# A change to a kernel

A Trainium2 kernel in raw Bass. Each change is traced through the code before it is run; then its result is given, and at the end why.

## The inputs

From the reference program:

~~~python
D_MODEL = 1024
BATCH = 1
SEQ = 256
DEPTH = 2
EPS = 1e-6
ROPE_THETA = 500000.0
Q_BLOCK = 128
D_FF = 2816
NEG_BIG = -1e30
FORCE_SCORE = 1e9
A_HEADS = 6
A_Q_RANK = 192
A_KV_RANK = 128
A_NOPE = 64
A_ROPE = 32
A_V = 64
B_HEADS = 6
B_KV_GROUPS = 2
B_HPG = B_HEADS // B_KV_GROUPS
B_DH = 64
B_ROT = B_DH // 4
CMP_LEN = 32
CMP_STRIDE = 16
SLC_LEN = 64
SLC_TOPN = 16
WINDOW = 512
C_HEADS = 4
C_DH = 32
C_ROT = C_DH // 4
MIX_WIDTH = A_HEADS * A_V + B_HEADS * B_DH + C_HEADS * 2 * C_DH
A_COLS = A_Q_RANK + A_KV_RANK + A_ROPE
B_COLS = B_HEADS * B_DH + 6 * B_KV_GROUPS * B_DH + 3 * B_HEADS
C_COLS = 3 * C_HEADS * 2 * C_DH
IN_COLS = A_COLS + B_COLS + C_COLS
DEPTH_2 = 1
D_MIX = 2 * D_MODEL
D_SSD = D_MIX // 2
D_SC = D_MIX - D_SSD
SSD_HEADDIM = 64
SSD_HEADS = D_SSD // SSD_HEADDIM
SSD_GROUPS = 4
SSD_HPG = SSD_HEADS // SSD_GROUPS
SSD_STATE = 128
SSD_CONV = 4
D_XBC = D_SSD + 2 * SSD_GROUPS * SSD_STATE
CHUNK = 128
SC_GROUPS = 16
SC_CONV = 3
N_META = 16
TOP_K = 2
def setup_inputs(seed=0):
    out = dict(first_inputs(seed))
    for name, value in second_inputs(seed + 1).items():
        if name != "x":
            out[name + "_2"] = value
    return out
def setup_inputs(seed=0):
    import zlib
    import numpy as np
    out = dict(_drawn_inputs(seed))
    spreads = {}
    factors = {'mla_q_norm': 6.252,
     'mla_kv_norm': 6.299,
     'nsa_pe_k': 5.56,
     'diff_sub_norm': 3.485,
     'ssd_conv_b_2': 2.965,
     'ssd_norm_2': 3.706,
     'sc_norm_2': 3.328,
     'norm_ffn_2': 3.145,
     'router_group_b_2': 4.363,
     'router_expert_b_2': 4.185,
     'norm_final_2': 2.833}
    for name, (base, spread) in spreads.items():
        noise = np.random.default_rng([zlib.crc32(name.encode()), seed]).standard_normal(out[name].shape)
        drawn = base * np.exp(spread * noise) if base else spread * noise
        out[name] = jnp.asarray(drawn.astype(out[name].dtype))
    for name, factor in factors.items():
        out[name] = (out[name] * factor).astype(out[name].dtype)
    return out
~~~

## The kernel

This version passes the check below. Parts that the changes do not touch are left out, as marked.

~~~python
from contextlib import ExitStack
import numpy as np
import concourse.bass as bass
from concourse import mybir
F32 = mybir.dt.float32
F32R = mybir.dt.float32r
BF16 = mybir.dt.bfloat16
I32 = mybir.dt.int32
ALU = mybir.AluOpType
ACT = mybir.ActivationFunctionType
AX = mybir.AxisListType.X
P = 128
D = 1024
KT = D // P
T = 256
META = 16
TT = T + META
# ... lines 18 to 119 left out
def build(nc, a, out):
    ctx = ExitStack()
    with ctx:
# ... lines 123 to 131 left out
        UH = sb("UH", [P, KT, TT], F32R)
# ... lines 133 to 160 left out
        psum = ctx.enter_context(nc.psum_tensor("psum", [P, 8, 512], F32))
# ... lines 162 to 343 left out
        SEQ = slice(META, TT)
        CASTS = ((id_b, K_ID), (tri_b, K_TRI), (one_b, K_ONE), (maskT_b, K_MASKT))
        def late_norm_pool(pool, i):
            def fold(dst, src):
                pool.tensor_tensor(TMP[:, dst, SEQ], TMP[:, dst, SEQ], TMP[:, src, SEQ], ALU.add)
# ... lines 349 to 353 left out
            pool.tensor_tensor(TMP[:, 0:2, SEQ], TMP[:, 0:2, SEQ], TMP[:, 4:6, SEQ], ALU.add).then_inc(summed, 1)
        def late_norm_pe(pe, i):
            pe.wait_ge(consts_in, 32)
            pe.wait_ge(summed, i + 1)
            for k in range(2):
                mm = pe.matmul(psum[:, 6, SEQ], K[:, K_ONE], TMP[:, k, SEQ], start=(k == 0), stop=(k == 1))
            mm.then_inc(stat, 1)
        def late_norm_act(act, i, gain, free=None, unit=None):
            if free is not None:
                act.wait_ge(unit_used, free)
            for j in range(4):
                act.wait_ge(x_ready, 4 * i + (j + 1))
                for k in (2 * j, 2 * j + 1):
                    ins = act.activation(UH[:, k, SEQ], X[:, k, SEQ], ACT.Copy, scale=gain(k))
# ... lines 368 to 370 left out
            for half in range(2):
                k = slice(4 * half, 4 * half + 4)
                act.activation(TMP[:, k, SEQ], X[:, k, SEQ], ACT.Square).then_inc(squares, 1)
        def late_std_act(act, i):
            act.wait_ge(stat, i + 1)
            act.activation(STD[:, SEQ], psum[:, 6, SEQ], ACT.Sqrt, scale=1.0 / D, bias=eps[:, :]).then_inc(std, 1)
        def late_low(dve, i, j, gain):
            dve.wait_ge(u_high, 4 * i + (j + 1))
            for k in (2 * j, 2 * j + 1):
                ins = dve.scalar_tensor_tensor(out=UL[:, k, SEQ], in0=X[:, k, SEQ], scalar=gain(k), in1=UH[:, k, SEQ].bitcast(F32),
                                               op0=ALU.mult, op1=ALU.subtract)
            ins.then_inc(u_low, 1)
        def late_rstd(dve, i):
            dve.wait_ge(std, i + 1)
            dve.reciprocal(RSTD[:, SEQ], STD[:, SEQ])
# ... lines 386 to 388 left out
        RSTD2 = RSTD[:, SEQ].unsqueeze(1).to_broadcast([P, 2, T])
# ... lines 390 to 411 left out
        def mlp_pe(pe, f, i, g, c0):
            def projection(bank, g_, c, first, norm=False):
                s = c % 3
                unit_ready(pe, g_, c)
                for m in range(2):
                    if norm and m:
                        late_norm_pe(pe, i)
                    for k in range(KT):
# ... lines 420 to 422 left out
                        mm = mm3(pe, psum[:, bank, m * T:(m + 1) * T], high[s][:, w], low[s][:, w],
                                 UH[:, k, SEQ], UL[:, k, SEQ], start=(m == 0 and k == 0), stop=(k == KT - 1))
# ... lines 425 to 542 left out
        def mlp_residual(dve, f, g, c, i=None, gain=None):
            for j in range(4):
# ... lines 545 to 548 left out
                dve.scalar_tensor_tensor(out=X[:, 2 * j:2 * j + 2, SEQ], in0=two(psum[:, j, :]), scalar=0.5,
                                         in1=X[:, 2 * j:2 * j + 2, SEQ], op0=ALU.mult, op1=ALU.add).then_inc(x_ready, 1)
# ... lines 551 to 671 left out
        def mixer_pe(pe, l, g, i):
            def half_unit(j, m):
                s = (C1 + j) % 3
                for k in range(KT):
# ... lines 676 to 678 left out
                    mm = mm3(pe, psum[:, PROJ_BANK[j], m * T:(m + 1) * T], high[s][:, w], low[s][:, w],
                             UH[:, k, SEQ], UL[:, k, SEQ], start=(m == 0 and k == 0), stop=(k == KT - 1))
# ... lines 681 to 748 left out
            def out_part(k, ds_):
                u, m = OUT_OF[k]
                s = (C2 + u) % 3
                for d in ds_:
                    w = slice(m * D + d * P, m * D + d * P + P)
                    mm = mm3(pe, psum[:, d // 2, (d % 2) * T:(d % 2 + 1) * T], high[s][:, w], low[s][:, w],
                             UH[:, k, SEQ], UL[:, k, SEQ], start=(k == 0 and d % 2 == 0), stop=True)
# ... lines 756 to 936 left out
        def mixer_act(act, l, g):
# ... lines 938 to 952 left out
            def feature_high(k):
                act.wait_ge(PM.sem, PM.at(f"ot{k}", l))
                act.activation(UH[:, k, SEQ], psum[:, O_BANK, T:2 * T], ACT.Copy).then_inc(AM.sem, AM.inc(f"high{k}"))
            def out_high(mark, ready, k0, n, bank):
                act.wait_ge(PM.sem, PM.at(ready, l))
                act.activation(UH[:, k0:k0 + n, SEQ], psum[:, bank, 0:n * T].rearrange("p (k t) -> p k t", k=n), ACT.Copy)\
# ... lines 959 to 1072 left out
        def mixer_dve(dve, l, g, i):
# ... lines 1074 to 1138 left out
            def feature_low(k):
                dve.wait_ge(AM.sem, AM.at(f"high{k}", l))
                dve.tensor_tensor(UL[:, k, SEQ], psum[:, O_BANK, T:2 * T], UH[:, k, SEQ].bitcast(F32), ALU.subtract)\
                   .then_inc(DM.sem, DM.inc(f"low{k}"))
            def out_low(mark, ready, k0, n, bank):
                dve.wait_ge(AM.sem, AM.at(ready, l))
                dve.tensor_tensor(UL[:, k0:k0 + n, SEQ], psum[:, bank, 0:n * T].rearrange("p (k t) -> p k t", k=n),
                                  UH[:, k0:k0 + n, SEQ].bitcast(F32), ALU.subtract).then_inc(DM.sem, DM.inc(mark))
# ... lines 1147 to 1311 left out
            for j in range(4):
# ... lines 1313 to 1316 left out
                dve.tensor_tensor(X[:, 2 * j:2 * j + 2, SEQ], two(psum[:, j, :]), X[:, 2 * j:2 * j + 2, SEQ], ALU.add)\
# ... lines 1318 to 1414 left out
        def hybrid_pe(pe):
            def z_unit(c):
# ... lines 1417 to 1419 left out
                for n in range(2):
                    t = slice(META + n * P, META + n * P + P)
                    for kk in range(4):
# ... lines 1423 to 1427 left out
                        pe.matmul(dst, UH[:, k, t], high[s][:, w], start=(k == 0), stop=False, skip_group_check=True)
                        pe.matmul(dst, UL[:, k, t], high[s][:, w], start=False, stop=False, skip_group_check=True)
                        mm = pe.matmul(dst, UH[:, k, t], low[s][:, w], start=False, stop=(k == KT - 1), skip_group_check=True)
# ... lines 1431 to 1433 left out
            for k in range(KT):
                mm = pe.matmul(psum[:, 6, 0:T], GFE[:, k:k + 1].to_broadcast([P, P]), TMP[:, k, SEQ], start=(k == 0), stop=(k == KT - 1))
            mm.then_inc(QM.sem, QM.inc("stat"))
            pe.wait_ge(BM.sem, BM.at("m_n"))
            for k in range(KT):
                mm = pe.transpose(psum[:, 4, k * META:k * META + META], METAN[0:META, k * P:k * P + P], K[0:META, 0:META])
# ... lines 1440 to 1447 left out
            for n in range(2):
                mm = pe.matmul(psum[:, 7, n:n + 1], RSTD[0:1, META + n * P:META + n * P + P], K[0:1, K_ONE][:, 0:1],
# ... lines 1450 to 1585 left out
            for i in range(12):
# ... lines 1587 to 1602 left out
                for m in range(2):
                    for k in range(KT):
                        w = slice(k * 256 + m * P, k * 256 + m * P + P)
                        if kind == 2:
                            mm = mm3(pe, psum[:, pair, m * T:(m + 1) * T], high[s][:, w], low[s][:, w], UNH[:, k, SEQ], UNL[:, k, SEQ],
# ... lines 1608 to 1614 left out
            def to_tokens(k):
                pe.wait_ge(residual, k // 2 + 1)
                for n in range(2):
                    mm = pe.transpose(psum[:, 4 + 2 * n + k // 4, (k % 4) * P:(k % 4) * P + P],
                                      X[:, k, META + n * P:META + n * P + P], K[:, K_ID])
                if k == 3:
                    mm.then_inc(QM.sem, QM.inc("x_t0"))
                mm = pe.matmul(psum[0:20, 0, 0:T], WRG[:, k, :], X[:, k, SEQ], start=(k == 0), stop=(k == KT - 1))
                if k == KT - 1:
                    mm.then_inc(QM.sem, QM.inc("x_t1"))
            for u in range(8):
# ... lines 1626 to 1635 left out
                for d in range(KT):
                    for a_ in range(2):
                        k = 2 * r + a_
                        xh, xl = (UH[:, k, SEQ], UL[:, k, SEQ]) if k < 8 else (YH[:, k - 8, :], YL[:, k - 8, :])
# ... lines 1640 to 1652 left out
        def hybrid_act(act):
# ... lines 1654 to 1665 left out
            act.activation(YTOK[0:META, :], METAN[0:META, :], ACT.Square, accum_out=MSS[0:META, 0:1])
            act.drain()
            act.activation(MSS[0:META, 1:2], MSS[0:META, 0:1], ACT.Sqrt, scale=1.0 / D, bias=eps[0:META, :]).then_inc(BM.sem, BM.inc("m_std"))
            act.activation(WDTH[:, :, :], WDT[:, :, :], ACT.Copy).then_inc(BM.sem, BM.inc("wdt_h"))
            act.wait_ge(QM.sem, QM.at("stat"))
            act.activation(STD[:, SEQ], psum[:, 6, 0:T], ACT.Sqrt, scale=1.0 / D, bias=eps2[:, :]).then_inc(BM.sem, BM.inc("std"))
            act.wait_ge(EM.sem, EM.at("m_r"))
            act.activation(METAN[0:META, :], METAN[0:META, :], ACT.Copy, scale=MSS[0:META, 2:3]).then_inc(BM.sem, BM.inc("m_n"))
# ... lines 1674 to 1682 left out
            for k in range(KT):
                ins = act.activation(X[:, k, SEQ], X[:, k, SEQ], ACT.Copy, scale=GC[:, 48 + k:49 + k])
# ... lines 1685 to 1733 left out
            def y_high(n):
                act.wait_ge(QM.sem, QM.at(f"f{n}"))
                c0, w = CHUNKS[n]
                for b in range(2):
                    ins = act.activation(UH[:, 4 * b:4 * b + 4, c0:c0 + w],
# ... lines 1739 to 1822 left out
        def hybrid_dve(dve):
            dve.memset(DTX[:, :, :], 0.0)
            dve.wait_ge(BM.sem, BM.at("m_std"))
            dve.reciprocal(MSS[0:META, 2:3], MSS[0:META, 1:2]).then_inc(EM.sem, EM.inc("m_r"))
# ... lines 1827 to 1829 left out
            dve.reciprocal(RSTD[:, SEQ], STD[:, SEQ]).then_inc(EM.sem, EM.inc("rs"))
            dve.wait_ge(QM.sem, QM.at("meta_t"))
            dve.tensor_tensor(UN[:, :, 0:META], psum[:, 4, 0:P].rearrange("p (k t) -> p k t", k=KT),
                              GC[:, 56:64].unsqueeze(2).to_broadcast([P, KT, META]), ALU.mult)
            dve.drain()
            split_low(dve, G2, 2)
            for half in range(2):
                for k in range(4 * half, 4 * half + 4):
                    ins = dve.scalar_tensor_tensor(out=UN[:, k, SEQ], in0=X[:, k, SEQ], scalar=GG[:, k:k + 1], in1=RSTD[:, SEQ],
# ... lines 1839 to 1911 left out
            def y_low_of(n):
                dve.wait_ge(BM.sem, BM.at(f"uhy{n}"))
                c0, w = CHUNKS[n]
                for b in range(2):
                    ins = dve.tensor_tensor(UL[:, 4 * b:4 * b + 4, c0:c0 + w], psum[:, FEAT_B[b], :].rearrange("p (k t) -> p k t", k=4),
                                            UH[:, 4 * b:4 * b + 4, c0:c0 + w].bitcast(F32), ALU.subtract)
# ... lines 1918 to 1933 left out
            for i in range(12):
# ... lines 1935 to 1956 left out
                else:
                    dve.wait_ge(unit_used, used(G2, c))
                    dve.tensor_tensor(YSC[:, 2 * j:2 * j + 2, :], CV[:, :, SEQ], two(psum[:, pair, :]), ALU.mult).then_inc(EM.sem, EM.inc(f"sc{j}"))
# ... lines 1960 to 2019 left out
            for j in range(4):
# ... lines 2021 to 2024 left out
                dve.tensor_tensor(X[:, 2 * j:2 * j + 2, SEQ], two(psum[:, j, :]), X[:, 2 * j:2 * j + 2, SEQ], ALU.add).then_inc(residual, 1)
        def hybrid_pool(pool):
            pool.wait_ge(squares, 2 * N6 + 1)
            pool.tensor_tensor(FOLD[:, 0:2, :], TMP[:, 0:2, SEQ], TMP[:, 2:4, SEQ], ALU.add)
            pool.wait_ge(squares, 2 * N6 + 2)
            pool.tensor_tensor(FOLD[:, 2:4, :], TMP[:, 4:6, SEQ], TMP[:, 6:8, SEQ], ALU.add)
# ... lines 2031 to 2034 left out
            pool.tensor_tensor(X[:, :, SEQ], X[:, :, SEQ], H[:, 0:1, 0:T].to_broadcast([P, KT, T]), ALU.mult).then_inc(HM.sem, HM.inc("res"))
# ... lines 2036 to 2087 left out
        h_trans = sem("expert_h_transposed")
        selected = sem("expert_selected")
        gathered = sem("expert_gathered")
        ug_high = sem("expert_ug_high")
        ug_low = sem("expert_ug_low")
        w_gathered = sem("expert_w_gathered")
        y_high = sem("expert_y_high")
        y_low = sem("expert_y_low")
        scattered = sem("expert_scattered")
        added = sem("expert_added")
        final_sq = sem("final_squares")
        G_B, U_B, Y_B, T_B, W_B = 0, 1, 2, 4, 7
        GATHER_B = (5, 6)
        SCATTER_B = (2, 5)
        h_flat = H[:, :, :].rearrange("p m t -> p (m t)")[:, 0:DE]
        sg_flat = SG[:, :, :].rearrange("p m t -> p (m t)")[:, 0:DE]
        hh4 = HH[:, :, :].rearrange("p m t -> p (m t)")[:, 0:DE].rearrange("p (m s) -> p m s", m=4)
        hl4 = HL[:, :, :].rearrange("p m t -> p (m t)")[:, 0:DE].rearrange("p (m s) -> p m s", m=4)
        def halves(ap):
            return ap.rearrange("p (b f) -> p b f", b=2)
        def unit_of(j, kind, u):
            if kind < 2:
                return (4 if j else 0) + 6 * max(j - 1, 0) + 2 * kind + u
            return (8 + 6 * j if j < 3 else 22) + u
        def expert_order():
            for j in range(PER_GROUP):
                for kind in (0, 1):
                    for u in range(2):
                        yield j, kind, u
                if j:
                    yield j - 1, 2, 0
                    yield j - 1, 2, 1
            yield PER_GROUP - 1, 2, 0
            yield PER_GROUP - 1, 2, 1
        assert [unit_of(*x) for x in expert_order()] == list(range(PASS_UNITS))
        assert PASS_UNITS % RAWS == 0 and PASS_UNITS % SPLITS == 0
        def expert_high(act, q, g, e, free=None):
            act.wait_ge(raw_loaded[(e + 3) % RAWS], 48 * q + 16 * (e // RAWS + 1))
            act.wait_ge(unit_used, 3 * g + (EU + e) if free is None else free)
            act.activation(high_x[e % SPLITS][:, :], raw_x[(e + 3) % RAWS][:, :], ACT.Copy).then_inc(unit_high, 1)
        def expert_low(dve, g, e):
            dve.wait_ge(unit_high, 3 * g + (EU + e + 1))
            dve.tensor_tensor(low_x[e % SPLITS][:, :], raw_x[(e + 3) % RAWS][:, :], high_x[e % SPLITS][:, :].bitcast(F32),
                              ALU.subtract).then_inc(unit_low, 1)
        def expert_load(sp, group, j, kind, u):
            e = unit_of(j, kind, u)
            s = (e + 3) % RAWS
            if kind < 2:
                w = a[("expert_w_gate_2", "expert_w_up_2")[kind]]
                row = group * (PER_GROUP * D) + (j * D + u * 512)
                dst, src = raw_x[s][:, :].rearrange("p (k f) -> p k f", k=4), w[bass.ds(row, 512), :]
            else:
                row = group * (PER_GROUP * DE) + (j * DE + u * 256)
                dst, src = raw_x[s][:, :].rearrange("p (k f) -> p k f", k=2), a["expert_w_down_2"][bass.ds(row, 256), :]
            sp.dma_start(dst, src.rearrange("(k p) f -> p k f", p=P)).then_inc(raw_loaded[s], 16)
        def first_loads_sp(sp):
            sp.wait_ge(ssd_over, 1)
            sp.dma_start(GAINF[:, :], a["norm_ffn_2_row"].to_broadcast([P, D])).then_inc(gains_in, 16)
            sp.dma_start(GAINL[:, :], a["norm_final_2"].to_broadcast([P, D])).then_inc(gains_in, 16)
            for unit in list(expert_order())[0:5]:
                expert_load(sp, 0, *unit)
        def expert_sp(sp):
            order = list(expert_order())
            def load_some(q, group, units):
                g = G2 + q * (PASS_UNITS // 3)
                for unit in units:
                    sp.wait_ge(unit_low, 3 * g + (EU + unit_of(*unit) - RAWS + 4))
                    expert_load(sp, group, *unit)
            for e, c in ((5, EU - 2), (6, EU - 1), (7, EU - 1)):
                sp.wait_ge(unit_low, 3 * G2 + c + 4)
                expert_load(sp, 0, *order[e])
            with sp.Fori(0, GROUPS - 1) as q:
                load_some(q, q, order[RAWS:])
                load_some(q + 1, q + 1, order[:RAWS])
            load_some(GROUPS - 1, GROUPS - 1, order[RAWS:])
            sp.wait_ge(EM.sem, EM.at("plan"))
            extra = sp.value_load(PLAN[0:1, 0:1], min_val=0, max_val=1)
            group = sp.value_load(PLAN[0:1, 1:2], min_val=0, max_val=3)
            load_some(GROUPS, group, order[:AHEAD])
            with sp.If(extra > 0):
# ... lines 2168 to 2177 stand in the diff
            pe.matmul(psum[:, 2, 4:8], tri_b[:, :], OH[:, 1, :], start=False, stop=True, skip_group_check=True)
# ... lines 2179 to 2184 stand in the diff
                mm = pe.matmul(psum[:, 3, n * P:n * P + P], POS0[:, n:n + 1].to_broadcast([P, P]), K[:, K_ID],
                               start=(n == 0), stop=True, skip_group_check=True)
            mm.then_inc(QM.sem, QM.inc("position_b"))
        def router_act(act):
            act.wait_ge(QM.sem, QM.at("x_t0"))
            for n in range(2):
                ins = act.activation(XTK[:, n, 0:512], psum[:, 4 + 2 * n, :], ACT.Copy)
            ins.then_inc(BM.sem, BM.inc("xt0"))
            for n in range(2):
                act.activation((sg_flat, h_flat)[n], psum[:, 4 + 2 * n, :], ACT.Square, accum_out=SS[:, n, 0:1])
            expert_high(act, 0, G2, 0, used(G2, EU - 2))
            act.wait_ge(QM.sem, QM.at("x_t1"))
            for n in range(2):
                ins = act.activation((hh4, hl4)[n].rearrange("p m s -> p (m s)"), psum[:, 5 + 2 * n, :], ACT.Square, accum_out=SS[:, n, 1:2])
            ins.then_inc(BM.sem, BM.inc("ss"))
            act.wait_ge(EM.sem, EM.at("ss_sum"))
            act.activation(RS[:, 2:4], RS[:, 0:2], ACT.Sqrt, scale=1.0 / D, bias=eps[:, :]).then_inc(BM.sem, BM.inc("u_std"))
            for n in range(2):
                ins = act.activation(XTK[:, n, 512:D], psum[:, 5 + 2 * n, :], ACT.Copy)
            ins.then_inc(BM.sem, BM.inc("xt1"))
            expert_high(act, 0, G2, 1, used(G2, EU - 1))
            act.wait_ge(EM.sem, EM.at("g_sub"))
            act.activation(RT[:, :, 24:28], RT[:, :, 24:28], ACT.Exp).then_inc(BM.sem, BM.inc("g_exp"))
            evacuate_act(act, 0)
            expert_high(act, 0, G2, 2)
            act.wait_ge(EM.sem, EM.at("t_sub"))
            act.activation(RT[:, :, 84:85], RT[:, :, 84:85], ACT.Exp).then_inc(BM.sem, BM.inc("t_exp"))
        def router_dve(dve):
            def c(n, m=None):
                return RT[:, :, n:(n + 1 if m is None else m)]
            def wide(n):
                return c(n).to_broadcast([P, 2, 4])
            tie = K[:, K_TIE].unsqueeze(1).to_broadcast([P, 2, 4])
            def first_max(values, m, eq, m2, onehot):
                dve.tensor_reduce(c(m), values, AX, ALU.max)
                dve.drain()
                dve.tensor_tensor(c(eq, eq + 4), values, wide(m), ALU.is_ge)
                dve.drain()
                dve.tensor_tensor(c(eq, eq + 4), c(eq, eq + 4), tie, ALU.mult)
                dve.drain()
                dve.tensor_reduce(c(m2), c(eq, eq + 4), AX, ALU.max)
                dve.drain()
                return dve.tensor_tensor(c(onehot, onehot + 4), c(eq, eq + 4), wide(m2), ALU.is_equal)
            dve.wait_ge(gains_in, 32)
            dve.wait_ge(BM.sem, BM.at("xt0"))
            for n in range(2):
                dve.tensor_tensor(UTF[:, n, 0:512], XTK[:, n, 0:512], GAINF[:, 0:512], ALU.mult)
            expert_low(dve, G2, 0)
            dve.wait_ge(QM.sem, QM.at("x_t1"))
            dve.tensor_copy(LGT[0:20, :], psum[0:20, 0, 0:T]).then_inc(EM.sem, EM.inc("logits_t"))
            dve.wait_ge(BM.sem, BM.at("ss"))
            dve.tensor_tensor(RS[:, 0:2], SS[:, :, 0], SS[:, :, 1], ALU.add).then_inc(EM.sem, EM.inc("ss_sum"))
            dve.drain()
            dve.wait_ge(BM.sem, BM.at("u_std"))
            dve.reciprocal(RS[:, 0:2], RS[:, 2:4])
            dve.drain()
            dve.wait_ge(QM.sem, QM.at("router"))
            for n in range(2):
                dve.scalar_tensor_tensor(out=RT[:, n, 0:20], in0=psum[:, 1, n * 20:n * 20 + 20], scalar=RS[:, n:n + 1],
                                         in1=RB20[:, :], op0=ALU.mult, op1=ALU.add)
            dve.drain()
            first_max(c(0, 4), 20, 28, 22, 32)
            dve.drain()
            dve.tensor_copy(OH[:, :, :], c(32, 36)).then_inc(EM.sem, EM.inc("group"))
            dve.tensor_tensor(c(24, 28), c(0, 4), wide(20), ALU.subtract).then_inc(EM.sem, EM.inc("g_sub"))
            dve.tensor_tensor(c(108, 112), c(32, 36), K[:, K_IDX].unsqueeze(1).to_broadcast([P, 2, 4]), ALU.mult)
            dve.wait_ge(BM.sem, BM.at("xt1"))
            for n in range(2):
                dve.tensor_tensor(UTF[:, n, 512:D], XTK[:, n, 512:D], GAINF[:, 512:D], ALU.mult)
            dve.wait_ge(QM.sem, QM.at("counts"))
            dve.tensor_tensor(c(104, 108), psum[:, 2, 0:8].rearrange("p (n f) -> p n f", n=2), c(32, 36), ALU.mult)
            dve.tensor_scalar(PX[:, 0:4], psum[:, 2, 8:12], float(P), None, ALU.is_gt)
            dve.drain()
            dve.tensor_reduce(c(100), c(104, 108), AX, ALU.add)
            dve.tensor_reduce(c(102), c(108, 112), AX, ALU.add)
            dve.tensor_tensor(PX[:, 4:8], PX[:, 0:4], K[:, K_IDX], ALU.mult)
            dve.drain()
            dve.tensor_scalar(c(101), c(100), float(P), None, ALU.is_gt)
            dve.tensor_scalar(c(103), c(102), -1.0, float((GROUPS - 1) * P), ALU.mult, ALU.add)
            dve.scalar_tensor_tensor(out=c(104), in0=c(100), scalar=-1.0, in1=c(102), op0=ALU.add, op1=ALU.add)
# ... lines 2265 to 2325 left out
        def evacuate_act(act, q):
            for half in range(2):
                act.wait_ge(gathered, 2 * q + (half + 1))
                act.activation(UH[:, 4 * half:4 * half + 4, 0:P], psum[:, GATHER_B[half], :].rearrange("p (k s) -> p k s", k=4),
                               ACT.Copy).then_inc(ug_high, 1)
        def evacuate_dve(dve, q):
            for half in range(2):
                dve.wait_ge(ug_high, 2 * q + (half + 1))
                dve.tensor_tensor(UL[:, 4 * half:4 * half + 4, 0:P], psum[:, GATHER_B[half], :].rearrange("p (k s) -> p k s", k=4),
                                  UH[:, 4 * half:4 * half + 4, 0:P].bitcast(F32), ALU.subtract).then_inc(ug_low, 1)
# ... lines 2336 to 2346 left out
        def expert_pe(pe):
            passes = GROUPS + pe.value_load(PLAN[0:1, 0:1], min_val=0, max_val=1)
            def projection(bank, g, j, kind):
                for u in range(2):
# ... lines 2351 to 2353 left out
                    for kk in range(4):
                        k = 4 * u + kk
                        w = slice(kk * 512, kk * 512 + 512)
                        pe.matmul(psum[:, bank, :], UH[:, k, 0:P], high_x[s][:, w], start=(k == 0), stop=False)
                        pe.matmul(psum[:, bank, :], UL[:, k, 0:P], high_x[s][:, w], start=False, stop=False)
                        mm = pe.matmul(psum[:, bank, :], UH[:, k, 0:P], low_x[s][:, w], start=False, stop=(k == KT - 1))
# ... lines 2360 to 2508 left out
        def start_small_sp(sp):
            sp.wait_ge(mixer_free, LAYERS + 1)
            sp.dma_start(METAN[0:META, :], a["meta_tokens_2"]).then_inc(small2_in, 16)
# ... lines 2512 to 2530 left out
        def start_act_program(act):
# ... lines 2532 to 2542 left out
            for j in range(2):
                act.activation(X[:, 2 * j:2 * j + 2, SEQ], two(psum[:, 1 + j, :]), ACT.Copy).then_inc(x_ready, 1)
# ... lines 2545 to 2551 left out
        def start_dve_program(dve):
# ... lines 2553 to 2581 left out
            for j in range(2, 4):
                dve.tensor_copy(X[:, 2 * j:2 * j + 2, SEQ], two(psum[:, 1 + j, :])).then_inc(x_ready, 1)
# ... lines 2584 to 2706 left out
~~~

## The check

Each version is built for the chip and then run in the instruction-level simulator with its race detector on. The run must end, and the outputs must be finite and agree with the reference within bounds. A version can fail by a data race, a semaphore race, a deadlock, NaN or inf, wrong values, a read of memory that it has not written, or a refusal by the build. The simulator fills memory that was never written with NaN and refuses most reads of bytes that still belong to an earlier tile.

## Change 1, to the kernel above

~~~diff
--- before.py
+++ after.py
@@ -2168,10 +2168,15 @@
                 load_some(GROUPS, group, order[AHEAD:])
                 load_some(GROUPS + 1, group, order[:AHEAD])
         def router_pe(pe):
+            def beside(count):
+                for n in range(count):
+                    pe.matmul(psum[:, 3, 0:T], UH[:, n % KT, 0:P], UH[:, n % KT, SEQ], start=True, stop=True)
+            beside(14)
             pe.wait_ge(EM.sem, EM.at("logits_t"))
             for n in range(2):
                 mm = pe.transpose(psum[:, 1, n * 20:n * 20 + 20], LGT[0:20, n * P:n * P + P], K[0:20, 0:20])
             mm.then_inc(QM.sem, QM.inc("router"))
+            beside(10)
             pe.wait_ge(EM.sem, EM.at("group"))
             pe.matmul(psum[:, 2, 0:4], tri_b[:, :], OH[:, 0, :], start=True, stop=True, skip_group_check=True)
             pe.matmul(psum[:, 2, 4:8], one_b[:, :], OH[:, 0, :], start=False, stop=False, skip_group_check=True)
@@ -2179,6 +2184,7 @@
             pe.matmul(psum[:, 2, 8:12], one_b[:, :], OH[:, 0, :], start=False, stop=False, skip_group_check=True)
             pe.matmul(psum[:, 2, 8:12], one_b[:, :], OH[:, 1, :], start=False, stop=True, skip_group_check=True)\
               .then_inc(QM.sem, QM.inc("counts"))
+            beside(24)
             pe.wait_ge(BM.sem, BM.at("xt1"))
             gather_pe(pe, 0)
             for n in range(2):
~~~

### Trace

1. Hunk 1a adds `beside(count)` in `router_pe`. It issues `pe.matmul(psum[:, 3, 0:T], UH[:, n % KT, 0:P], UH[:, n % KT, SEQ], start=True, stop=True)`, touching PSUM bank 3 columns 0:256 and UH columns 0:128 and 16:272. Hunk 1b calls `beside(14)` before the `logits_t` wait. Hunk 1c calls `beside(10)` after the `router` increment. Hunk 2 calls `beside(24)` after `counts` and before the `xt1` wait. No semaphore, pool or allocation changes.

2. Legality and shapes. At n=0 the stationary operand is [128 partitions, 128 columns] and the moving operand is [128, 256]. The output is [128, 256] fp32, or 1024 bytes, within one 2 KiB bank. At n=7 the slice is k=7. At n=8 it returns to k=0, and at n=23 it is k=7 again. `UH` is `[P, KT, TT]` F32R with KT=8 and TT=272, so SEQ = 16:272 stays in bounds. Both operands are F32R in SBUF and the output is in PSUM. This closes.

3. Is bank 3 free at `beside(14)`? The out projection writes `psum[:, d // 2, ...]`, so d=6 and 7 fill bank 3. DVE reads it in `dve.tensor_tensor(X[:, 2 * j:2 * j + 2, SEQ], two(psum[:, j, :]), ...).then_inc(residual, 1)` at j=3. PE passes `pe.wait_ge(residual, k // 2 + 1)` in `to_tokens`; at k=7 that is 4, the increment after the bank 3 read. `x_t1` comes from that k=7 work, and the `logits_t` copy depends on it. The exact call site joining the two functions is left out, but the data chain places the router afterwards. Other users of bank 3 in omitted lines cannot be examined. The printed reader closes.

4. Does the added output spoil the later position result? After `beside(24)` and the gather, `pe.matmul(psum[:, 3, n * P:n * P + P], POS0..., start=(n == 0), ...)` clears the bank's bits at n=0 and overwrites 0:128. At n=1 the bits for 128:256 are clear, so that part is overwritten as well. The Trainium skill's PSUM page states this zero-region rule and says PE matmuls complete in program order. The router transposes use bank 1 and the counts use bank 2, so their accumulation is untouched. Values left in bank 3 do not survive into the position columns.

5. Do the UH reads race with the expert evacuation? `evacuate_act` writes `UH[:, 4 * half:4 * half + 4, 0:P]` after `act.wait_ge(gathered, 2 * q + (half + 1))`. For q=0 the thresholds are 1 and 2, awaiting the gather. `gather_pe(pe, 0)` follows all 48 added matmuls on PE, so their reads finish before such completions. This closes the write-after-read question, with the gather body itself left out.

6. Who writes UH columns 0:128 before the first added read? The layer code writes `UH[:, k, SEQ]` in `late_norm_act` and `feature_high`, and `UH[:, k0:k0 + n, SEQ]` in `out_high`. All of these begin at column 16. The start program shown writes X, not UH.

7. Could `y_high` fill columns 0:16? It writes `UH[:, 4 * b:4 * b + 4, c0:c0 + w]` with `c0, w = CHUNKS[n]`; the definition of `CHUNKS` is left out. The companion `y_low_of` pairs the same slice with `psum[:, FEAT_B[b], :].rearrange("p (k t) -> p k t", k=4)`, which has 512/4 = 128 columns, so w must be 128 for every called n. `z_unit` divides tokens as `META + n * P`, giving 16:144 and 144:272. The out projection consumes `UH[:, k, SEQ]`, 256 columns, which two such chunks cover exactly. A chunk from 0 would need a third piece 256:272 of width 16, which the 128-column expression cannot supply. The shapes place y's writes at 16:272.

8. Could the meta tokens fill the gap? Their normalised values go to `UN[:, :, 0:META]`, and the split operands are named `UNH` and `UNL`. The printed UH consumers before the expert phase use SEQ, `t` starting at META, or `c0:c0 + w`, the slice placed at 16:272 in step 7. The first printed write covering 0:16 is `evacuate_act`, which by step 5 waits for a gather queued after `beside(24)`. At n=0, `UH[:, 0, 0:P]` therefore reads columns 0:15 unwritten, beside written columns 16:127. These 16 stationary columns become output partitions 0:15 and carry the memory fill, NaN. All eight k slices show the same gap.

9. Does the discarded result excuse the read? Step 4 shows that bank 3 is overwritten, so wrong final numbers are not expected. The read of UH still takes place, and the check names reads of memory the version has not written as failures.

10. Ranking: bank 3 reuse and the evacuation close. The fault met first is the first matmul of `beside(14)`, on any schedule, reading UH columns 0:15 before any printed writer. The remaining doubt is an initialisation in omitted lines. The forecast is a refusal for an unwritten read.

Verdict before the run: it reads memory that it has not written, or goes out of bounds (chance of passing: 14 in 100).

### Result

The version read memory that it had not written, or went out of bounds.

~~~text
RuntimeError: Attempt to read data for sbuf tensor UH (id: 17) accessed memory that's partially uninitialized
~~~

## Trying a fix

Step 8 found it: the message's `UH` is partially uninitialized because the stationary slice `0:P` includes columns 0:15, which nothing printed has written by then. The repair must supply 128 written columns; `META:META + P`, columns 16:143, lies inside the moving operand's `SEQ`.

~~~diff
--- before.py
+++ after.py
@@ -2171,5 +2171,5 @@
             def beside(count):
                 for n in range(count):
-                    pe.matmul(psum[:, 3, 0:T], UH[:, n % KT, 0:P], UH[:, n % KT, SEQ], start=True, stop=True)
+                    pe.matmul(psum[:, 3, 0:T], UH[:, n % KT, META:META + P], UH[:, n % KT, SEQ], start=True, stop=True)
             beside(14)
             pe.wait_ge(EM.sem, EM.at("logits_t"))
~~~

Both operands now stay in columns 16:271, which the out projection has already read for k 0 to 7. All 48 matmuls and their shapes remain. The evacuation still waits for a gather queued behind them, and the position matmul at n=0 still restarts bank 3. What remains is a left-out use of bank 3 that the first fault may have hidden, likely a small risk. Chance of passing: 90 in 100.

The patched version passed the check.

The run confirms that the read fault is gone and that no second fault stood behind it; the patched version was not run on a chip. The patch cures the fault: every added operand now lies in columns 16 to 271. It keeps all 48 matmuls, adds no wait and gives up nothing of the change. The three `beside` calls were tested together, so none is proven alone.

## Why change 1 failed

The rule is the check's own, a read of memory never written, and it applies even to a discarded product. In the kernel before the change, the expert `projection` also reads `UH[:, k, 0:P]`, but `evacuate_act` fills `0:P` first, after waiting on `gathered`.

On a chip the failing version would likely do no harm (not run): stationary columns 0 to 15 feed only output partitions 0 to 15 of bank 3. The later position matmul with `start=(n == 0)` clears the bank's written bits, and both position writes overwrite columns 0 to 255, as the Trainium skill's PSUM page gives the `first_mm` rule.

The trace in hindsight. Steps 6 and 8 decided it, and they hold. The result settles the doubt in step 10 about an initialisation in omitted lines. Step 7 rested on the left-out `CHUNKS`; its inference from the 128-column expression was sound enough, and the message bears out the gap. Steps 3 and 5 leaned in part on the left-out call site and gather body; the patched version, with the same three `beside` calls, raised no fault there. Recounted: 14 + 10 + 24 = 48 matmuls, and 7 // 2 + 1 = 4 for `residual`.

To carry over. When added instructions read a live buffer, even for a result that is discarded, compare every element of each operand slice with the writes already made at that point in the program, since a slice that later code reads legally may not be filled yet.
